# A change to a kernel

A Trainium2 kernel in raw Bass for eight cores. Each change is traced through the code before it is run; then its result is given, and at the end why.

## The inputs

From the reference program:

~~~python
D_MODEL = 1024
BATCH = 4
SEQ = 8192
DEPTH = 1
DEC_BATCH = 16
DEC_SEQ = 64
PAST_LEN = 1024
CHUNK = 64
POOL_WINDOWS = (2, 4, 8, 16)
N_POOL_GROUPS = len(POOL_WINDOWS)
POOL_WIDTH = D_MODEL // 2
POOL_GROUP_DIM = POOL_WIDTH // N_POOL_GROUPS
POOL_HIST = max(POOL_WINDOWS) - 1
GMLP_CHUNK = 128
N_GMLP_HEADS = 4
GMLP_WIDTH = D_MODEL - POOL_WIDTH
GMLP_HEAD_DIM = GMLP_WIDTH // N_GMLP_HEADS
MIX_WIDTH = POOL_WIDTH + GMLP_WIDTH
IN_WIDTH = POOL_WIDTH + 2 * GMLP_WIDTH
D_FF = 4 * D_MODEL
EPS = 1e-6
kernel_name = "hymba_pool_gmlp_stream_step"
def setup_inputs(seed: int = 0) -> dict:
    key = jax.random.key(seed)
    ks = jax.random.split(key, 16)
    f32 = jnp.float32
    nrm = lambda k, s, sc: jax.random.normal(k, s, f32) * sc
    return {
        "x_prompt": nrm(ks[0], (BATCH, SEQ, D_MODEL), 1.0),
        "x_sample": nrm(ks[1], (DEC_BATCH, DEC_SEQ, D_MODEL), 1.0),
        "state_pool": nrm(ks[2], (DEPTH, DEC_BATCH, POOL_HIST, POOL_WIDTH), 1.0),
        "norm1_g": 1.0 + nrm(ks[3], (DEPTH, D_MODEL), 0.02),
        "w_in": nrm(ks[4], (DEPTH, D_MODEL, IN_WIDTH), D_MODEL ** -0.5),
        "pool_w": nrm(ks[5], (DEPTH, N_POOL_GROUPS, POOL_GROUP_DIM, POOL_GROUP_DIM), POOL_GROUP_DIM ** -0.5),
        "pool_scale": 1.0 + nrm(ks[6], (DEPTH, POOL_WIDTH), 0.1),
        "gmlp_ws": nrm(ks[7], (DEPTH, N_GMLP_HEADS, GMLP_CHUNK, GMLP_CHUNK), GMLP_CHUNK ** -0.5),
        "gmlp_b": 1.0 + nrm(ks[8], (DEPTH, N_GMLP_HEADS, GMLP_CHUNK), 0.1),
        "w_out": nrm(ks[9], (DEPTH, MIX_WIDTH, D_MODEL), MIX_WIDTH ** -0.5),
        "norm2_g": 1.0 + nrm(ks[10], (DEPTH, D_MODEL), 0.02),
        "w_up": nrm(ks[11], (DEPTH, D_MODEL, D_FF), D_MODEL ** -0.5),
        "w_down": nrm(ks[12], (DEPTH, D_FF, D_MODEL), D_FF ** -0.5),
        "normf_g": 1.0 + nrm(ks[13], (D_MODEL,), 0.02),
    }
~~~

## The kernel

This version passes the check below. Parts that the changes do not touch are left out, as marked.

~~~python
import contextlib
import numpy as np
import concourse.bass as bass
import concourse.mybir as mybir
from concourse.bass_utils import run_bass_kernel_spmd
F32 = mybir.dt.float32
BF16 = mybir.dt.bfloat16
I32 = mybir.dt.int32
AF = mybir.ActivationFunctionType
ALU = mybir.AluOpType
NCORES = 8
D = 1024
NT = 3
TOK = NT * 128
TB = [0, 3, 6, 10, 14, 18, 22, 26, 30, 33]
UB = [0, 3] + list(range(6, 33, 2)) + [33]
NS, NU, NB = len(TB) - 1, len(UB) - 1, TB[-1]
LAST, LASTU, LASTB = NS - 1, NU - 1, NB - 1
AW = 16 + TOK
NRING = 5
NXB = 10
NHB = 3
NSTG = 2
EPS = 1e-6
RSQRT_MAGIC = 0x5f3759df
PORD = (3, 6, 2, 1, 5, 7, 4)
USES = {1: ((0, 0, 1), (1, 1, 1)), 2: ((1, 0, 1), (1, 1, -1)), 3: ((0, 1, 1), (1, 1, 1)), 4: ((0, 0, 1), (1, 0, 1)),
        5: ((0, 0, 1), (0, 1, -1)), 6: ((1, 1, 1),), 7: ((0, 0, 1),)}
COMBOS = ((3, (1, 0), (1, 1), 1), (6, (0, 0), (1, 0), 1), (1, (0, 0), (1, 1), -1), (7, (0, 1), (1, 1), 1), (4, (0, 1), (0, 0), 1))
UPO = (0, 2, 4, 6, 1, 3, 5, 7)
POOL_W = (2, 4, 8, 16)
C_INV, C_PSC, C_HIST, NCONST = 0, 64, 68, 196
def unit_of(t):
    return max(u for u in range(NU) if UB[u] <= t)
def tile_of(t):
    return max(j for j in range(NS) if TB[j] <= t)
def units_of(j):
    return [u for u in range(NU) if tile_of(UB[u]) == j]
def wide(u):
    return (UB[u + 1] - UB[u]) * 128
def chunks(u):
    return (4, 2) if wide(u) == 256 else (2, 4)
def squared(t):
    return tile_of(t) < 2 or tile_of(t) == LAST
class Sig:
    def __init__(self, name, step=1):
        self.name, self.step, self.n, self.sem, self.at = name, step, 0, None, {}
    def hit(self, *key):
        self.n += self.step
        self.at[key] = self.n
        return self.sem, self.step
class Eng:
    def __init__(self, e):
        self.e, self.seen = e, {}
    def wait_ge(self, sig, *key):
        if self.e is None:
            return
        v = sig.at[key]
        if self.seen.get(sig.name, 0) < v:
            self.e.wait_ge(sig.sem, v)
            self.seen[sig.name] = v
class Count:
    def op(self, *a, **k):
        return self
# ... lines 65 to 67 left out
def opening():
    s = [("fill", 8, None), ("g1b", 0), ("g1b", 1),
         ("sq1", 0), ("fill", 6, ("x", 0)), ("fill", 2, ("sq", 0)), ("va1", 0), ("sr1", 0), ("rc1", 0), ("ap1", 0),
         ("fill", 3, ("rs", 0)),
         ("sq1", 2), ("va1", 2), ("trp1", 0), ("sq1", 1), ("va1", 1), ("sr1", 2), ("rc1", 2), ("ap1", 2), ("sqh",),
         ("sr1", 1), ("rc1", 1), ("ap1", 1), ("fill", 6, ("sq", 2)), ("vh", 0, 0, 0), ("fill", 5, ("rs", 2)),
         ("trp1", 2), ("sq1", 4), ("fill", 2, ("rs", 1)), ("trp1", 1), ("chh",), ("cc1", 4), ("ap1", 4), ("aph",),
         ("sq1", 3), ("vh", 0, 2, 0), ("vh", 0, 1, 0), ("wi", 0, 2), ("trp1", 4), ("wi", 0, 3), ("halot",),
         ("vh", 1, 1, 0), ("halom",), ("cc1", 3), ("ap1", 3), ("wi", 0, 0), ("trp1", 3), ("pl", 0, 0), ("wi", 0, 1),
         ("sq1", 5), ("cc1", 5), ("ap1", 5),
         ("vh", 1, 1, 1), ("vh", 1, 0, 0), ("vh", 0, 0, 1), ("vh", 1, 0, 1), ("vh", 0, 1, 1), ("vh", 0, 2, 1),
         ("pl", 0, 1), ("wi", 0, 4), ("trp1", 5), ("wi", 0, 5), ("wi", 0, 6), ("vh", 1, 2, 0), ("pw",), ("gm", 0, 0),
# ... lines 80 to 83 left out
    s += [("gm", 1, k) for k in range(4)] + [("mx", 1, 0), ("wo", 0, 0, 0), ("pl", 1, 3), ("ah", 1), ("wo", 0, 0, 1), ("ap2", 0),
# ... lines 85 to 88 left out
                                             ("trp2", 2), ("wo", 1, 1, 1), ("ap2", 4), ("sq2", 4), ("wo", 1, 2, 0), ("va2", 4),
                                             ("trp2", 3), ("wo", 1, 2, 1), ("ap2", 5), ("sq2", 5), ("pup", 0, 0, 0, 0), ("va2", 5),
                                             ("trp2", 4)]
    s += [("st", q) for q in range(4)]
    s += [("pup", 0, 0, 0, m) for m in range(1, 4)] + [("pup", 0, 0, 1, 0), ("pup", 0, 0, 1, 1), ("trp2", 5),
                                                       ("pup", 0, 0, 1, 2), ("pup", 0, 0, 1, 3)]
    return s
def weave(steps, into):
    return [x for k, st in enumerate(steps) for x in [st] + into.get(k, [])]
def front(u):
    nb, t0 = UB[u + 1] - UB[u], UB[u]
    f = [[("v", u, n)] for n in range(nb)] + ([[("vc",)]] if u == LASTU else [])
    f += [[("wi", u, 0), ("wi", u, 1)], [("wi", u, 2), ("pl", u, 0), ("wi", u, 3)], [("pl", u, 1), ("wi", u, 4), ("wi", u, 5)],
          [("wi", u, 6), ("wi", u, 7), ("pl", u, 2)], [("pl", u, 3), ("ah", u)] + ([("so",)] if u == LASTU else []),
          [("gm", u, k) for k in range(4)] + [("mx", u, 0)], [("mx", u, 1), ("mx", u, 2)], [("mx", u, 3)]]
    w = []
    for n in range(nb):
        w += [[("wo", u, n, 0), ("wo", u, n, 1)] + ([("ap2", t0 + n)] if squared(t0) else []) + [("sq2", t0 + n)]]
    return f, w
def norm2(u):
    ts = range(UB[u], UB[u + 1])
    return [("va2", t) for t in ts] if squared(UB[u]) else [("ch2", u)] + [("ap2", t) for t in ts]
def xconv(u, c0, c1):
    return [[("xt", u, c), ("xc", u, c)] for c in range(c0, c1)]
def put(into, at, *lists):
    for k, x in enumerate(lists):
        into.setdefault(at + k, []).extend(x)
def pair_mid():
    s = []
    for c in range(4):
        for h in range(2):
            q = 4 * c + h
            s += [("pup", i, c, h, m) for i in range(2) for m in range(4) if (i, c) != (0, 0)] + [("rl", q + 5), ("st", q + 4)]
        for hh in range(2):
            q = 4 * c + 2 + hh
            if c < 3:
                s += [("pdn", i, c, hh, n) for i in range(2) for n in range(NT)] + [("rl", q + 5)] + ([("st", q + 4)] if q + 4 < 16 else [])
    s = [x for x in s if x != ("st", 16) and x != ("st", 17)]
    for i in range(2):
        for hh in range(2):
            s += [("pdn", i, 3, hh, n) for n in range(NT)]
            if i == 1:
                s += [("rl", 19 + hh)]
    at = {st: k for k, st in enumerate(s)}
    into = {}
    for c in range(4):
        spots = [("pdn", 0, c, 1, n) for n in range(3)] + [("pdn", 1, c, 1, n) for n in range(3)]
        if c == 3:
            spots = spots[0:1] + [("pdn", 0, 3, 1, 1), ("pdn", 0, 3, 1, 2), ("pdn", 1, 3, 0, 0), ("pdn", 1, 3, 0, 1)]
        for i in range(5):
            put(into, at[spots[i]], [("bc", c, i), ("bs", c, i)])
    a = at[("pup", 1, 0, 0, 0)]
    put(into, a, [("xt", 2, 0), ("xt", 2, 1)])
    a = at[("pdn", 0, 0, 0, 0)]
    put(into, a, [("sq1", 6)], [("sq1", 7)], [("xc", 2, 0), ("xt", 2, 2)], [("xc", 2, 1), ("xt", 2, 3)], [("ch1", 2), ("sq1", 8)], [("rb", 2), ("sq1", 9)])
    a = at[("pdn", 0, 0, 1, 0)]
    put(into, a, [], [("ch1", 3)], [("xc", 2, 2), ("xt", 3, 0)], [("rb", 3)], [("xc", 2, 3), ("xt", 3, 1)])
    spots = [k for k, st in enumerate(s) if st[0] in ("pup", "pdn")]
    k0 = spots.index(at[("pup", 0, 1, 0, 1)])
    for u in (2, 3):
        f, w = front(u)
        for part in f:
            put(into, spots[k0], part)
            k0 += 1
        k0 += 4
        for part in w:
            put(into, spots[k0], part)
            k0 += 1
        put(into, spots[k0], [("ch2", u)])
        if u == 2:
            for c in range(4):
                put(into, spots[k0 + 2 * c], [("xc", 3, c)] + ([("xt", 3, c + 2)] if c < 2 else []))
        put(into, spots[k0 + 1], [("ap2", UB[u])])
        if u == 2:
            put(into, spots[k0 + 2], [("ap2", 7)])
        k0 += 8
    put(into, at[("pdn", 0, 3, 0, 0)], [("trp2", 6), ("ap2", 9)], [("trp2", 7)], [("trp2", 8)])
    put(into, at[("pdn", 0, 3, 1, 0)], [("trp2", 9)])
    put(into, at[("pdn", 0, 3, 1, 2)], [("sqf", 0), ("sqf", 1), ("sqf", 2), ("chf", 0)])
    put(into, at[("pdn", 1, 3, 0, 0)], [("apf", 0), ("ys", 0)], [("apf", 1), ("ys", 1)], [("apf", 2), ("ys", 2)],
        [("xl", 10), ("xl", 11), ("xl", 12)], [("xt", 4, 0), ("xt", 4, 1)])
    return weave(s, into)
def period(j):
    base = 16 + 22 * (j - 2)
    s, into = [], {}
    rl = lambda q: [("rl", q + NRING)] if q + NRING < NLOADS else []
    ends = list(range(TB[j - 1], TB[j]))
    ue = units_of(j - 1)
    ups = [("up", j, m) for m in range(32)]
    put(into, 0, [("sqf", t) for t in ends[0:2]], [("sqf", t) for t in ends[2:]], [("chf", ue[0])])
    if len(ue) > 1:
        put(into, 5, [("chf", ue[1])])
    for n, t in enumerate(ends):
        put(into, 3 + n + (1 if n > 1 else 0), [("apf", t), ("ys", t)])
    if j < LAST:
        tn = [t for t in range(TB[j + 1] + 2, TB[j + 2]) if t > 12]
        un = units_of(j + 1)
        put(into, 8, [("xl", t) for t in tn])
        for u, at in ((un[0], 8), (un[1], 22)):
            ts = range(UB[u], UB[u + 1])
            put(into, at, *[[("sq1", t)] for t in ts])
            put(into, at + 2, [("ch1", u)], [("rb", u)])
        for c in range(4):
            put(into, ((8, 9, 14, 15) if j == 2 else (3, 4, 10, 11))[c], [("xc", un[0], c)] + ([("xt", un[0], c + 2)] if c < 2 else []))
        put(into, 26, [("xt", un[1], 0), ("xt", un[1], 1)])
        put(into, 17, [("ac", j, "E1", k) for k in range(2)], [("ac", j, "E1", k) for k in range(2, 4)])
        f, w = front(un[0])
        put(into, 31 - len(f), *f)
    for m in range(32):
        if m % 4 == 3:
            into.setdefault(m, []).insert(0, ("rl", base + m // 4 + NRING))
    s = weave(ups, into)
    if j == LAST:
        for kg in range(4):
            s += [("dn", j, 0, kg)] + rl(base + 8 + kg)
        return s + [("tl", n) for n in range(NT)]
    s += [("ac", j, "A21", k) for k in range(4)]
    dms = [("dm", j, p, h) for p in PORD for h in range(2)]
    into = {}
# ... lines 208 to 218 left out
    for c in range(nc):
        step = [("xc", ub, c)] + ([("xt", ub, c + 2)] if c + 2 < nc else [])
        if c < 2:
            s[s.index(("up", j, 28 + c)) + 1:s.index(("up", j, 28 + c)) + 1] = step
# ... lines 223 to 227 left out
    into[6] = fb[-3] + fb[-2] + fb[-1] + into[6]
    put(into, 3, [x for part in fb[:-8] for x in part], fb[-8] + fb[-7], fb[-6] + fb[-5] + fb[-4])
# ... lines 230 to 232 left out
    if j + 2 < NS:
        put(into, 12, [("xt", ub + 1, 0), ("xt", ub + 1, 1)])
    return s + weave(dms, into)
NLOADS = 16 + 22 * 6 + 16
def build_nc():
    nc = bass.Bass("TRN2", target_bir_lowering=False, dynamic_dma_scratch_size=8192)
    def din(name, shape, dt=F32):
        return nc.dram_tensor(name, list(shape), dt, kind="ExternalInput").ap()
    def dout(name, shape, dt=F32):
        return nc.dram_tensor(name, list(shape), dt, kind="ExternalOutput").ap()
    xall = din("xall", [NB * 128, D])
    xh = din("xh", [16, D])
    xt = din("xt", [13, 128, 8, 256])
    xtl = din("xtl", [128, 8, 128])
    consts = din("consts", [128, NCONST])
# ... lines 248 to 263 left out
    scr = nc.dram_tensor("scr", [16, 128, 8, 512], BF16, kind="Internal").ap()
    cmb = nc.dram_tensor("cmb", [8, 2, 128, 8, 512], BF16, kind="Internal").ap()
    TL = opening() + pair_mid()
# ... lines 267 to 273 left out
    with contextlib.ExitStack() as es:
        def sb(name, shape, dt):
            return es.enter_context(nc.sbuf_tensor(name, list(shape), dt))
        X = sb("X", [128, NXB, D], F32)
        XH = X[0:16, 6, :]
        HB = [sb(f"HB{j}", [128, D], BF16) for j in range(NHB)]
        HT = sb("HT", [128, 8, 256], BF16)
        H2T0 = sb("H2T0", [128, 8, 512], BF16)
        A = sb("A", [128, 4, AW], F32)
        PQ = [sb(f"PQ{j}", [128, AW], F32) for j in range(2)]
        DT = sb("DT", [128, 4, 256], BF16)
        UT = sb("UT", [128, 4, 256], BF16)
        V = sb("V", [128, 2, 512], BF16)
        S = sb("S", [128, 5, 16, 256], BF16)
        SFLAT = S[:].rearrange("p a k t -> p (a k t)")
        ST = SFLAT[:, 0:32 * TOK].rearrange("p (m t) -> p m t", t=TOK)
        S4 = S[:, 0:4, :, :].rearrange("p (f h) k t -> p f h k t", f=2)
        QUAD = {"A11": S[:, 0, :, :], "A21": S[:, 1, :, :], "A12": S[:, 2, :, :], "A22": S[:, 3, :, :], "E1": S[:, 4, :, :]}
        CB = [SFLAT[:, 12288 + 2048 * b:14336 + 2048 * b].rearrange("p (k c) -> p k c", c=512) for b in range(2)]
        G1B = SFLAT[:, 12288:14336].bitcast(F32)
        H2T = [H2T0[:, :, 0:TOK], SFLAT[:, 16384:16384 + 8 * TOK].rearrange("p (k t) -> p k t", t=TOK)]
        STG = [sb(f"STG{b}", [128, 512], F32) for b in range(NSTG)]
        VF = STG[0][:]
        HT0 = ST[:, 8:16, :]
        HTH = SFLAT[:, 0:128].rearrange("p (k t) -> p k t", t=16)
        DT0 = SFLAT[:, 14336:14336 + 4 * TOK].rearrange("p (k t) -> p k t", t=TOK)
        PWT = SFLAT[:, 15872:16384].rearrange("p (g c) -> p g c", g=4)
        ONE = SFLAT[0:1, 2304:2560].bitcast(F32)
        WIN = sb("WIN", [128, 3, 4096], BF16)
        WINC = WIN[:, 0:2, :].rearrange("p q (h k c) -> p q h k c", h=2, k=8)
        WINV = WIN[:, 2, :].rearrange("p (h k c) -> p h k c", h=2, k=8)
        WOUT = sb("WOUT", [128, 2, 8, 512], BF16)
        RING = [sb(f"RING{s}", [128, 8, 512], BF16) for s in range(NRING)]
        G1C = sb("G1C", [128, 8], F32)
        R1 = [sb(f"R1{b}", [128, 256], F32) for b in range(2)]
        T16 = R1[0][:, 0:16]
        G2B = sb("G2B", [128, D], F32)
        GFB = sb("GFB", [128, D], F32)
        WARM = sb("WARM", [1, 1], F32)
        JUNK = sb("JUNK", [128, D], BF16)
        ONES = sb("ONES", [128, 128], F32)
        DG = PQ[1]
        IDB = sb("IDB", [128, 128], BF16)
        PWF = S[:, 4, 12:16, :].rearrange("p k t -> p (k t)").bitcast(F32).rearrange("p (g c) -> p g c", g=4)
        CST = sb("CST", [128, NCONST], F32)
        PSC = CST[:, C_PSC:C_PSC + 4]
        INVC = CST[:, C_INV:C_INV + 64]
        HSA = CST[:, C_HIST:C_HIST + 128].rearrange("p (g s t) -> p g s t", s=2, t=16)
        WSMT = sb("WSMT", [128, 4, 128], BF16)
        WSMTS = sb("WSMTS", [128, 4, 128], BF16)
        BB = sb("BB", [128, 4, 128], F32)
        GT = PQ[0]
        KINDS = ("1", "2", "f", "h")
        SS = {k: sb("SS" + k, [128, 14], F32) for k in KINDS}
        RS = {k: sb("RS" + k, [128, 14], F32) for k in KINDS}
        VAR = {k: sb("VAR" + k, [128, 14], F32) for k in KINDS}
        NWT, NW2 = sb("NWT", [128, 14], F32), sb("NW2", [128, 14], F32)
        ps = es.enter_context(nc.psum_tensor("ps", [128, 8, 512], F32))
        ROW = ST[0:1, 0:6, :].rearrange("p a b -> p (a b)").bitcast(F32)
        WRAW = RING[4]
        sigs = {}
        def sig(name, step=1):
            sigs[name] = Sig(name, step)
            return sigs[name]
        P_FILL, P_G1, P_TR, P_WI, P_V, P_GM, P_WO = (sig("p_" + n) for n in ("fill", "g1", "tr", "wi", "v", "gm", "wo"))
        P_FOLD, P_HALO, P_UP, P_DN, P_DM = (sig("p_" + n) for n in ("fold", "halo", "up", "dn", "dm"))
        A_SQ, A_RT, A_HT, A_A, A_U, A_V, A_RE = (sig("a_" + n) for n in ("sq", "rt", "ht", "a", "u", "v", "re"))
        A_FOLD, A_HALO, A_Y, A_XC = (sig("a_" + n) for n in ("fold", "halo", "y", "xc"))
        D_SET, D_G1, D_BC, D_AC, D_PA, D_A, D_UF, D_RS, D_VA, D_HB, D_DT, D_AH = (sig("d_" + n) for n in ("set", "g1", "bc", "ac", "pa", "a", "uf", "rs", "va", "hb", "dt", "ah"))
        D_GT, D_MX, D_WO, D_ST, D_DN, D_Y, D_PW, D_C = (sig("d_" + n) for n in ("gt", "mx", "wo", "st", "dn", "y", "pw", "c"))
        XL = [sig(f"xl{b}", 16) for b in range(NXB)]
        XS = [sig(f"xs{b}", 16) for b in range(2)]
        YS = [sig(f"ys{b}", 16) for b in range(NXB)]
        YT = [sig(f"yt{b}", 16) for b in range(2 * NT)]
        RL = [sig(f"rl{s}", 16) for s in range(NRING)]
        RC = [sig(f"rc{s}", 16) for s in range(NRING)]
        SCS = [sig(f"scs{s}", 16) for s in range(NRING)]
        LD = {k: sig("ld_" + k, 16) for k in ("row", "g1c", "id", "xh", "w00", "w01", "w10", "w11", "w20", "w21", "cst", "pw", "wsa", "wsb",
                                              "bb", "wr0", "wr1", "wo0", "wo1", "g2", "wsc", "wsd", "gf")}
        XT = [sig(f"xt{b}", 16) for b in range(NSTG)]
        CBS = [sig(f"cbs{b}", 16) for b in range(2)]
        P_RB, A_RB, D_DG = sig("p_rb"), sig("a_rb"), sig("d_dg")
        OUT = [sig(f"out{k}", 16) for k in range(4)]
        def xb(t):
            return X[:, t % NXB, :]
        def xl(t):
            return XS[t] if t < 2 else XL[t % NXB]
        def rl(seq):
            return (RC if seq < 16 else RL)[seq % NRING]
        def hbuf(kind, *a):
            return HB[hb_of[(kind,) + a]]
        def ht(u):
            return (HT0, H2T[1])[u] if u < 2 else HT[:, :, 0:wide(u)]
        def h2t(j):
            return H2T[j] if j < 2 else H2T0[:, :, 0:(TB[j + 1] - TB[j]) * 128]
        def part(name, u):
            if u > 1:
                return {"DT": DT, "UT": UT, "MIXT": UT, "V": V}[name]
            if (name, u) == ("DT", 0):
                return DT0
            o = {"DT": (None, 16), "UT": (24, 20), "MIXT": (24, 20), "V": (4, 28)}[name][u]
            t = ST[:, o:o + 4, :]
            return t.rearrange("p a b -> p (a b)").rearrange("p (n c) -> p n c", c=512) if name == "V" else t
        def segs(u):
            if u == LASTU:
                return [(16, 0, 64), (96, 64, 64)]
            return [(16, 0, wide(u))]
        def prev(u):
            return 0 if u == 2 else u - 1
        def xrow(u):
            w = wide(u)
            return R1[u % 2][:, 0:w].rearrange("q (n t) -> q n t", t=128)
        def quads(j, m):
            if j == LAST:
                return ST[:, m, :]
            q, m4 = UPO[m // 4], m % 4
            return S4[:, q % 2, :, (q // 2) * 4 + m4, :]
        def shaped(j, o):
            return o[:, 0:TOK] if j == LAST else o.rearrange("p (h t) -> p h t", h=2)
        LHS = {3: "A11", 6: "E1", 2: "A21", 1: "E1", 5: "A11", 7: "A12", 4: "A22"}
        NEED = {3: None, 6: "E1", 2: "A21", 1: "E1b", 5: "A11", 7: "A12", 4: None}
        def sources(seq):
            gi, q = divmod(seq - 16, 22)
            if gi < 6 and q < 8:
                return [(slice(0, 8), scr[UPO[q]], ("s", UPO[q]))]
            if gi < 6:
                p, h = PORD[(q - 8) // 2], (q - 8) % 2
                if p in (2, 5):
                    o, kk = (8, 0) if p == 2 else (12, 4)
                    return [(slice(4 * r, 4 * r + 4), scr[o + 2 * h + r][:, kk:kk + 4, :], ("s", o + 2 * h + r)) for r in range(2)]
                return [(slice(0, 8), cmb[p, h], ("c", p, 2 * h + 1))]
            q = seq - 148
            return [(slice(0, 8), scr[q], ("s", q))]
        def src_of(seq):
            c, r = divmod(seq, 4)
            return (w_up[2 * c + r], 2 * c + r) if r < 2 else (w_down[r - 2, c], 8 + (r - 2) * 4 + c)
        stored = {src_of(q)[1]: q for q in range(16)}
        combo_at = {p: i for i, (p, _, _, _) in enumerate(COMBOS)}
        def slot_users(seq):
            if seq < 16:
                c, r = divmod(seq, 4)
                if r < 2:
                    return [(P_UP, ("p", 1, c, r, 3)), (SCS[seq % NRING], (src_of(seq)[1],))]
                return [(P_DN, ("p", 1, c, r - 2, NT - 1)), (SCS[seq % NRING], (src_of(seq)[1],)), (D_BC, (c, 4))]
            gi, q = divmod(seq - 16, 22)
            if gi < 6:
                return [(P_UP, (gi + 2, 4 * q + 3))] if q < 8 else [(P_DM, (gi + 2, PORD[(q - 8) // 2], (q - 8) % 2))]
            q = seq - 148
            return [(P_UP, (LAST, 4 * q + 3))] if q < 8 else [(P_DN, (LAST, (q - 8) // 4, (q - 8) % 4, NT - 1))]
        bank_of = {}
        def mlp_done(t):
            j = tile_of(t)
            return (D_DN, ("p", j, 3, 1, t - TB[j])) if j < 2 else (D_PA, (j, PORD[-1]))
        def pe_program(e, x):
            free = [(b, None) for b in range(8)]
            def take(key, evac):
                b, last = free.pop(0)
                if last is not None:
                    e.wait_ge(last[0], *last[1])
                bank_of[key] = b
                open_[key] = (b, evac)
                return ps[:, b, :]
            def bank(key):
                return ps[:, bank_of[key], :]
            def close(key):
                free.append(open_.pop(key))
            open_ = {}
            def win_ready(p, h):
                e.wait_ge(LD[f"w{p}{h}"], 0)
            def ht_ready(u, n):
                if u < 2:
                    e.wait_ge(A_HT, 1, UB[u] + n)
                else:
                    e.wait_ge(A_XC, u, chunks(u)[0] - 1)
            def h2_ready(j):
                for t in range(TB[j], TB[j + 1]):
                    e.wait_ge(A_HT, 2, t)
            fills = 0
            for st in TL:
                k = st[0]
                if k == "fill":
                    e.wait_ge(D_SET, "zero")
                    if st[2] is not None:
                        what, t = st[2]
                        if what == "x":
# ... lines 459 to 463 left out
                    for _ in range(st[1]):
                        o = take(("fill", fills), (P_FILL, (fills,)))
                        x.matmul(o[:, 0:TOK], lhsT=H2T0[:, 0, 0:128], rhs=H2T0[:, 0, 0:TOK], start=True,
                                 stop=True).then_inc(*P_FILL.hit(fills))
                        close(("fill", fills))
                        fills += 1
                elif k == "g1b":
# ... lines 471 to 473 left out
                    o = take(st, (D_G1, (h,)))
                    x.matmul(o, lhsT=ONE[:], rhs=ROW[:, h * 512:h * 512 + 512], start=True, stop=True).then_inc(*P_G1.hit(h))
                    close(st)
                elif k in ("trp1", "trp2"):
# ... lines 478 to 481 left out
                    for c in range(8):
                        ins = x.transpose(out=o[:, c * 128:(c + 1) * 128], in_=hbuf(f"ap{kind}", t)[:, c * 128:(c + 1) * 128],
                                          identity=IDB[:])
                    ins.then_inc(*P_TR.hit(kind, t))
                    close(st)
                elif k == "halot":
                    e.wait_ge(D_HB, "aph")
                    o = take(st, (A_HT, (0, 0))).bitcast(BF16)
                    for c in range(8):
                        ins = x.transpose(out=o[:, c * 16:(c + 1) * 16], in_=hbuf("aph")[0:16, c * 128:(c + 1) * 128],
                                          identity=IDB[0:16, 0:16])
                    ins.then_inc(*P_TR.hit(0, 0))
                    close(st)
# ... lines 495 to 519 left out
                    for h in range(h0, h1):
                        win_ready(2, h)
                    ht_ready(u, n)
                    key = ("v", u, n)
                    o = take(key, (A_V, (u, n))) if h0 == 0 else bank(key)
                    for c in range(8):
                        ins = x.matmul(o[:, h0 * 256:h1 * 256].rearrange("p (h c) -> p h c", c=256),
                                       lhsT=ht(u)[:, c, n * 128:(n + 1) * 128], rhs=WINV[:, h0:h1, c, :], start=(c == 0), stop=(c == 7))
                    if h1 == 2:
                        ins.then_inc(*P_V.hit(u, n))
                        close(key)
                elif k == "rb":
                    u = st[1]
                    w = wide(u)
                    e.wait_ge(D_SET, "ones")
                    e.wait_ge(D_DG, u)
                    o = take(st, (A_RB, (u,)))
                    x.matmul(o[:, 0:w], lhsT=ONES[:], rhs=DG[:, 0:w], start=True, stop=True).then_inc(*P_RB.hit(u))
                    close(st)
                elif k == "gm":
                    u, q = st[1:]
                    nb = wide(u) // 128
                    for n in range(nb):
                        e.wait_ge(A_V, u, n)
                    e.wait_ge(LD["wsa"], 0)
                    e.wait_ge(LD["wsb"], 0)
                    if u == LASTU:
                        e.wait_ge(LD["wsc"], 0)
                        e.wait_ge(LD["wsd"], 0)
                        e.wait_ge(D_C, "vcast")
                    o = take(st, (D_GT, (u, q)))
                    for n in range(nb):
                        wm = WSMTS if UB[u] + n == LASTB else WSMT
                        ins = x.matmul(o[:, n * 128:(n + 1) * 128], lhsT=part("V", u)[:, n, q * 128:(q + 1) * 128], rhs=wm[:, q, :],
                                       start=True, stop=True)
                    ins.then_inc(*P_GM.hit(u, q))
                    close(st)
                elif k == "fold":
# ... lines 558 to 560 left out
                    o = take(st, (A_FOLD, (hh, q)))
                    x.matmul(o, lhsT=PWT[:, q, :], rhs=WRAW[:, hh * 4 + q, :], start=True, stop=True).then_inc(*P_FOLD.hit(hh, q))
                    close(st)
                elif k == "wo":
# ... lines 565 to 574 left out
                    close(st)
                elif k == "pup":
                    i, c, half, m4 = st[1:]
                    h2_ready(i)
# ... lines 579 to 656 left out
        def tail_pieces(n):
            return [(0, 512)] if n < NT - 1 else [(0, 256), (256, 512)]
        def act_program(e, x):
            def bank(key):
                return ps[:, bank_of[key], :]
            junk = [0]
            def square(kind, t, src, width, *key):
                p = src.shape[0]
                if junk[0]:
                    e.wait_ge(A_SQ, "j", junk[0])
                x.activation(out=JUNK[0:p, 0:width], in_=src, func=AF.Square,
                             accum_out=SS[kind][0:p, t:t + 1]).then_inc(*A_SQ.hit(*key))
                junk[0] += 1
                A_SQ.at[("j", junk[0])] = A_SQ.n
            e.wait_ge(D_SET, "one")
            x.dma_start(out=PWF[:, 0, :], in_=ident[:, :]).then_inc(*LD["id"].hit(0))
            x.activation(out=WARM[:], in_=ONE[0:1, 0:1], func=AF.Sqrt).then_inc(*A_RT.hit("warm"))
            for st in TL:
                k = st[0]
                if k == "sq1":
                    t = st[1]
                    e.wait_ge(xl(t), t)
# ... lines 679 to 721 left out
                            e.wait_ge(P_UP, "p", 0, 3, 1, 3)
                        else:
                            e.wait_ge(P_UP, j - 1, 31)
                    x.activation(out=dst[:, :, n * 128:n * 128 + 128],
                                 in_=bank(st).bitcast(BF16)[:, 0:1024].rearrange("p (k t) -> p k t", t=128),
                                 func=AF.Copy).then_inc(*A_HT.hit(kind, t))
                elif k == "halot":
                    e.wait_ge(P_TR, 0, 0)
                    x.activation(out=HTH[:], in_=bank(st).bitcast(BF16)[:, 0:128].rearrange("p (k t) -> p k t", t=16),
                                 func=AF.Copy).then_inc(*A_HT.hit(0, 0))
                elif k == "halom":
                    e.wait_ge(P_HALO, 0)
                    x.activation(out=A[:, :, 0:16], in_=bank(st)[:, 0:64].rearrange("p (m t) -> p m t", t=16),
                                 func=AF.Copy).then_inc(*A_HALO.hit(0))
                elif k == "rb":
                    u = st[1]
                    e.wait_ge(P_RB, u)
                    if u > 3:
                        e.wait_ge(D_UF, u - 2, 3)
                    x.activation(out=R1[u % 2][:, 0:wide(u)], in_=bank(st)[:, 0:wide(u)], func=AF.Copy).then_inc(*A_RB.hit(u))
                elif k == "xc":
                    u, c = st[1:]
                    kc, w = chunks(u)[1], wide(u)
                    e.wait_ge(LD["g1c"], 0)
                    e.wait_ge(XT[c % NSTG], u, c)
                    e.wait_ge(P_WI, prev(u), 7)
                    e.wait_ge(P_V, prev(u), wide(prev(u)) // 128 - 1)
                    for i in range(kc):
                        ch = c * kc + i
                        ins = x.activation(out=HT[:, ch, 0:w], in_=STG[c % NSTG][:, i * w:i * w + w], func=AF.Copy, scale=G1C[:, ch:ch + 1])
                    ins.then_inc(*A_XC.hit(u, c))
                elif k == "wi":
                    u, m = st[1:]
                    if u >= 2:
                        if m >= 4:
                            e.wait_ge(D_UF, u, m - 4)
                            e.wait_ge(P_WO, prev(u), wide(prev(u)) // 128 - 1, 1)
                            x.activation(out=UT[:, m - 4, 0:wide(u)], in_=bank(st)[:, 0:wide(u)],
# ... lines 760 to 785 left out
                elif k == "fold":
                    hh, q = st[1], st[2]
                    e.wait_ge(P_FOLD, hh, q)
                    x.activation(out=WOUT[:, hh, q, :], in_=bank(st), func=AF.Copy).then_inc(*A_FOLD.hit(hh, q))
                elif k == "pup":
                    i, c, half, m4 = st[1:]
                    blk = (c % 2) * 16 + i * 8 + half * 4 + m4
# ... lines 793 to 827 left out
        def dve_program(e, x):
            def bank(key):
                return ps[:, bank_of[key], :]
            def newton(kind, c0, c1, names):
                VR, Y = VAR[kind][:, c0:c1], RS[kind][:, c0:c1]
# ... lines 833 to 840 left out
                    x.tensor_tensor(out=N1, in0=Y, in1=Y, op=ALU.mult).then_inc(*D_C.hit("now"))
                    e.wait_ge(D_C, "now")
                    x.scalar_tensor_tensor(out=N2, in0=N1, scalar=-0.5, in1=VR, op0=ALU.mult, op1=ALU.mult).then_inc(*D_C.hit("now"))
# ... lines 844 to 848 left out
                for nm in names[1:]:
                    D_RS.at[nm] = D_RS.n
            def newton_col(kind, t):
                c = t % NXB
# ... lines 853 to 861 left out
                    x.scalar_tensor_tensor(out=N2, in0=Y, scalar=VH, in1=Y, op0=ALU.mult, op1=ALU.mult).then_inc(*D_C.hit("now"))
                    e.wait_ge(D_C, "now")
                    ins = x.scalar_tensor_tensor(out=Y, in0=N2, scalar=1.5, in1=Y, op0=ALU.add, op1=ALU.mult)
                    if r < 2:
                        ins.then_inc(*D_C.hit("now"))
                ins.then_inc(*D_RS.hit(kind, t))
            def hb_free(st):
                at = hb_seq.index(st)
                if at >= NHB:
                    old = hb_seq[at - NHB]
                    if old[0] == "aph":
                        e.wait_ge(P_TR, 0, 0)
                    else:
                        e.wait_ge(P_TR, int(old[0][2]), old[1])
            def down_add(t, ps_, c0, c1):
                e.wait_ge(D_RS, "2", t)
                return x.scalar_tensor_tensor(out=xb(t)[:, c0:c1], in0=ps_, scalar=RS["2"][:, t % NXB:t % NXB + 1], in1=xb(t)[:, c0:c1],
                                              op0=ALU.mult, op1=ALU.add)
            prev_mx[0] = dg_last[0] = None
            x.memset(H2T0[:, 0:1, :], 0.0).then_inc(*D_SET.hit("zero"))
            x.memset(ONE[:], 1.0).then_inc(*D_SET.hit("one"))
            x.memset(ONES[:], 1.0).then_inc(*D_SET.hit("ones"))
            x.memset(WSMT[:], 0.0).then_inc(*D_SET.hit("wsm"))
            x.memset(WSMTS[:], 0.0).then_inc(*D_SET.hit("wsms"))
            x.memset(SS["h"][:], 0.0).then_inc(*D_SET.hit("ssh"))
            e.wait_ge(LD["id"], 0)
            x.tensor_copy(out=IDB[:], in_=PWF[:, 0, :]).then_inc(*D_SET.hit("id"))
            for st in TL:
                k = st[0]
                if k == "g1b":
                    h = st[1]
                    e.wait_ge(P_G1, h)
                    x.tensor_copy(out=G1B[:, h * 512:(h + 1) * 512], in_=bank(st)).then_inc(*D_G1.hit(h))
                elif k in ("va1", "va2"):
                    kind, t = k[2], st[1]
                    e.wait_ge(A_SQ, kind, t)
# ... lines 898 to 912 left out
                elif k == "wi" and st[1] >= 2:
                    u, m = st[1:]
                    w = wide(u)
                    src = bank(st)
                    e.wait_ge(P_WI, u, m)
                    e.wait_ge(A_RB, u)
                    if m < 4:
                        e.wait_ge(D_AH, u - 1)
                        if u < LASTU:
                            ins = x.tensor_tensor(out=A[:, m, 16:16 + w].rearrange("p (n t) -> p n t", t=128),
                                                  in0=src[:, 0:w].rearrange("p (n t) -> p n t", t=128), in1=xrow(u), op=ALU.mult)
                        else:
                            for (acol, tok0, ln) in segs(u):
                                ins = x.tensor_tensor(out=A[:, m, acol:acol + ln], in0=src[:, tok0:tok0 + ln],
                                                      in1=R1[u % 2][:, tok0:tok0 + ln], op=ALU.mult)
                        ins.then_inc(*D_A.hit(u, m))
                    else:
                        v3 = src[:, 0:w].rearrange("p (n t) -> p n t", t=128)
                        x.tensor_tensor(out=v3, in0=v3, in1=xrow(u), op=ALU.mult).then_inc(*D_UF.hit(u, m - 4))
                elif k == "rb":
                    u = st[1]
                    n, c0 = wide(u) // 128, UB[u] % NXB
                    e.wait_ge(D_RS, "1", UB[u + 1] - 1)
                    e.wait_ge(D_SET, "id")
                    e.wait_ge(D_C, "now")
                    x.tensor_tensor(out=DG[:, 0:n * 128].rearrange("p (n t) -> p n t", n=n), in0=IDB[:].unsqueeze(1).to_broadcast([128, n, 128]),
                                    in1=RS["1"][:, c0:c0 + n].unsqueeze(2).to_broadcast([128, n, 128]), op=ALU.mult).then_inc(*D_DG.hit(u))
                    dg_last[0] = u
                elif k == "bc":
                    c, i = st[1:]
                    n = 5 * c + i
                    p, a, b, sign = COMBOS[i]
                    for hh in range(2):
                        e.wait_ge(rl(4 * c + 2 + hh), 4 * c + 2 + hh)
                    if n < 2:
                        e.wait_ge(P_WO, 0, NT - 1, 1)
                        e.wait_ge(D_HB, "ap1", 5)
                    else:
                        e.wait_ge(CBS[n % 2], *divmod(n - 2, 5))
                    sl = [RING[(4 * c + 2 + hh) % NRING][:, 4 * f:4 * f + 4, :] for hh, f in (a, b)]
                    x.tensor_tensor(out=CB[n % 2], in0=sl[0], in1=sl[1], op=ALU.add if sign > 0 else ALU.subtract).then_inc(*D_BC.hit(c, i))
                elif k == "ac":
                    j, name, q = st[1:]
                    dst, a, b = {"E1": ("E1", "A21", "A11"), "A21": ("A21", "A21", "A22"), "E1b": ("E1", "A11", "A22"),
                                 "A11": ("A11", "A11", "A12"), "A12": ("A12", "A12", "A22")}[name]
# ... lines 958 to 990 left out
                elif k == "chh":
                    e.wait_ge(A_SQ, "h", 0)
                    newton("h", 0, 1, [("h", 0)])
                elif k in ("ch1", "ch2", "chf"):
                    kind, u = k[2], st[1]
                    ts = range(UB[u], UB[u + 1])
# ... lines 997 to 1031 left out
                elif k == "pw":
                    e.wait_ge(LD["pw"], 0)
                    e.wait_ge(LD["cst"], 0)
                    for q in range(4):
                        x.tensor_scalar(out=PWT[:, q, :], in0=PWF[:, q, :], scalar1=PSC[:, q:q + 1], scalar2=None,
                                        op0=ALU.mult).then_inc(*D_PW.hit(q))
                elif k == "pl":
                    u, q = st[1], st[2]
                    e.wait_ge(A_A if u < 2 else D_A, u, q)
                    if u == 0:
                        e.wait_ge(A_HALO, 0)
                        e.wait_ge(LD["cst"], 0)
                    else:
                        e.wait_ge(D_AH, u - 1)
                        if u > 1:
                            e.wait_ge(P_WO, prev(u), wide(prev(u)) // 128 - 1, 1)
                    if prev_mx[0] is not None:
                        e.wait_ge(D_MX, *prev_mx[0])
                    if dg_last[0] is not None:
                        e.wait_ge(P_RB, dg_last[0])
                    W = 160 if u == LASTU else 16 + wide(u)
                    cur, sh = A[:, q, :], 1
                    for lvl in range(q + 1):
                        lo = 2 * sh - 1
                        dst = PQ[lvl % 2]
                        e.wait_ge(D_C, "now")
                        x.tensor_tensor(out=dst[:, lo:W], in0=cur[:, lo:W], in1=cur[:, lo - sh:W - sh],
                                        op=ALU.add).then_inc(*D_C.hit("now"))
                        cur = dst
                        sh *= 2
                    e.wait_ge(D_C, "now")
                    dt = part("DT", u)
                    if u == 0:
                        x.scalar_tensor_tensor(out=dt[:, q, :], in0=cur[:, 16:16 + TOK], scalar=1.0 / POOL_W[q], in1=A[:, q, 16:16 + TOK],
                                               op0=ALU.mult, op1=ALU.subtract).then_inc(*D_C.hit("now"))
                        x.tensor_tensor(out=T16, in0=cur[:, 16:32], in1=INVC[:, q * 16:(q + 1) * 16],
                                        op=ALU.mult).then_inc(*D_C.hit("now"))
# ... lines 1069 to 1086 left out
                elif k == "vc":
                    e.wait_ge(A_V, LASTU, 0)
                    x.tensor_copy(out=V[:, 0, :], in_=VF).then_inc(*D_C.hit("vcast"))
                    D_C.at[("now",)] = D_C.n
                elif k == "mx":
                    u, q = st[1], st[2]
# ... lines 1093 to 1097 left out
                    e.wait_ge(D_C, "now")
                    if prev_mx[0] is not None:
                        e.wait_ge(D_MX, *prev_mx[0])
                    if npr > 0:
                        ins = x.tensor_tensor(out=GT[:, 0:npr * 128].rearrange("p (n c) -> p n c", c=128),
                                              in0=src[:, 0:npr * 128].rearrange("p (n c) -> p n c", c=128),
                                              in1=BB[:, q, :].unsqueeze(1).to_broadcast([128, npr, 128]), op=ALU.add)
                    if npr < nb:
                        ins = x.tensor_tensor(out=GT[:, npr * 128:nb * 128].rearrange("p (n c) -> p n c", c=64),
                                              in0=src[:, npr * 128:nb * 128].rearrange("p (n c) -> p n c", c=64),
                                              in1=BB[:, q, 0:64].unsqueeze(1).to_broadcast([128, 2, 64]), op=ALU.add)
                    ins.then_inc(*D_GT.hit(u, q))
                    e.wait_ge(D_GT, u, q)
                    e.wait_ge(A_U, u, q)
                    ut = part("UT", u)[:, q, 0:wide(u)]
                    x.tensor_tensor(out=ut, in0=GT[:, 0:wide(u)], in1=ut, op=ALU.mult).then_inc(*D_MX.hit(u, q))
                    prev_mx[0] = (u, q)
                elif k == "wo":
                    u, n, hh = st[1:]
# ... lines 1117 to 1122 left out
                    x.tensor_tensor(out=xb(t)[:, hh * 512:(hh + 1) * 512], in0=bank(st), in1=xb(t)[:, hh * 512:(hh + 1) * 512],
                                    op=ALU.add).then_inc(*D_WO.hit(u, n, hh))
                elif k == "pup":
                    i, c, half, m4 = st[1:]
                    blk = (c % 2) * 16 + i * 8 + half * 4 + m4
# ... lines 1128 to 1155 left out
                elif k == "tl":
# ... lines 1157 to 1159 left out
                    S = SS[kd]
                    pieces = tail_pieces(n)
                    e.wait_ge(A_SQ, "t", n, 0)
                    x.tensor_tensor(out=xb(t)[:, 0:512], in0=xb(t)[:, 0:512], in1=GFB[:, 0:512], op=ALU.mult).then_inc(*D_C.hit("now"))
                    x.tensor_scalar(out=S[:, 10:11], in0=S[:, 10:11], scalar1=D * EPS, scalar2=None, op0=ALU.add).then_inc(*D_C.hit("now"))
                    for pi, (c0, c1) in enumerate(pieces):
                        e.wait_ge(P_DN, "tl", n, pi)
                        down_add(t, bank(("tl", n, pi))[:, 0:c1 - c0], 512 + c0, 512 + c1).then_inc(*D_DN.hit("tl", n, pi))
                        if pi + 1 < len(pieces):
                            e.wait_ge(A_SQ, "t", n, 1 + pi)
                            e.wait_ge(D_C, "now")
                            x.tensor_tensor(out=S[:, 10:11], in0=S[:, 10:11], in1=S[:, 11 + pi:12 + pi], op=ALU.add).then_inc(*D_C.hit("now"))
                    lc = 10 + len(pieces)
                    e.wait_ge(A_SQ, "t", n, len(pieces))
                    e.wait_ge(D_C, "now")
                    x.tensor_scalar(out=VAR[kd][:, 10:11], in0=S[:, lc:lc + 1], scalar1=S[:, 10:11], scalar2=1.0 / D, op0=ALU.add,
                                    op1=ALU.mult).then_inc(*D_VA.hit("t", n))
                    e.wait_ge(A_RT, "t", n)
                    x.reciprocal(out=RS[kd][:, 10:11], in_=RS[kd][:, 10:11]).then_inc(*D_RS.hit("t", n))
                    e.wait_ge(D_RS, "t", n)
                    x.scalar_tensor_tensor(out=xb(t)[:, 512:1024], in0=xb(t)[:, 512:1024], scalar=RS[kd][:, 10:11], in1=GFB[:, 512:1024],
                                           op0=ALU.mult, op1=ALU.mult).then_inc(*D_Y.hit(t))
        prev_mx, dg_last = [None], [None]
        def pool_program(e, x):
            def load(dst, src, name):
                x.dma_start(out=dst, in_=src).then_inc(*LD[name].hit(0))
            def win(p, h):
                load(WIN[:, p, h * 2048:h * 2048 + 2048], w_in[p, h], f"w{p}{h}")
            def xload(t):
                x.dma_start(out=xb(t), in_=xall[t * 128:(t + 1) * 128, :]).then_inc(*xl(t).hit(t))
            def ring(seq):
                x.dma_start(out=RING[seq % NRING][:], in_=src_of(seq)[0]).then_inc(*rl(seq).hit(seq))
            xload(2)
            win(2, 0)
            load(XH, xh[:, :], "xh")
            xload(4)
            win(0, 1)
            xload(3)
            win(0, 0)
            win(2, 1)
# ... lines 1200 to 1225 left out
            for st in TL:
                k = st[0]
                if k == "rl" and st[1] < 16:
# ... lines 1229 to 1234 left out
                    ring(seq)
                elif k == "xt":
                    u, c = st[1:]
                    nch, kc = chunks(u)
                    if c >= NSTG:
                        e.wait_ge(A_XC, u, c - NSTG)
                    elif u > 2:
                        e.wait_ge(A_XC, u - 1, chunks(u - 1)[0] - NSTG + c)
                    src = xtl if u == LASTU else xt[u - 2]
                    x.dma_start(out=STG[c % NSTG][:, 0:kc * wide(u)].rearrange("p (k t) -> p k t", k=kc),
                                in_=src[:, c * kc:c * kc + kc, :]).then_inc(*XT[c % NSTG].hit(u, c))
# ... lines 1246 to 1261 left out
        def sp_program(e, x):
# ... lines 1263 to 1297 left out
            for s in YS:
                if s.n:
                    e.wait_ge(s, list(s.at)[-1][0])
            for s in YT + OUT:
                e.wait_ge(s, 0)
        nfill = sum(st[1] for st in TL if st[0] == "fill")
        for program in (pe_program, act_program, dve_program, pool_program, sp_program):
            program(Eng(None), Count())
        for s in sigs.values():
            s.n = 0
            s.sem = es.enter_context(nc.semaphore(s.name))
        block = es.enter_context(nc.Block())
        @block.tensor
        def _(x):
            pe_program(Eng(x), x)
        @block.scalar
        def _(x):
            act_program(Eng(x), x)
        @block.vector
        def _(x):
            dve_program(Eng(x), x)
        @block.gpsimd
        def _(x):
            pool_program(Eng(x), x)
        @block.sync
        def _(x):
            sp_program(Eng(x), x)
    return nc
_NC_CACHE = {}
def kernel(x_prompt, x_sample, state_pool, norm1_g, w_in, pool_w, pool_scale, gmlp_ws, gmlp_b,
# ... lines 1328 to 1332 left out
    B, S, _ = x_prompt.shape
    half = S // 2
    if "nc" not in _NC_CACHE:
        _NC_CACHE["nc"] = build_nc()
    nc = _NC_CACHE["nc"]
    cc = np.ascontiguousarray
    def cols(w, n):
        w = np.asarray(w, f32)[0]
        return cc(w.reshape(8, 128, n, 512).transpose(2, 1, 0, 3))
# ... lines 1342 to 1363 left out
    for c in range(NCORES):
# ... lines 1365 to 1375 left out
        m["xall"] = cc(xall)
        m["xt"] = cc(xall[768:4096].reshape(13, 256, 8, 128).transpose(0, 3, 2, 1))
        m["xtl"] = cc(xall[4096:].reshape(128, 8, 128).transpose(2, 1, 0))
        m["xh"] = cc(x_prompt[b, half - 16:half]) if hf == 1 else np.zeros((16, D), f32)
# ... lines 1380 to 1399 left out
~~~

## The check

Each version is built for the chip and then run in the instruction-level simulator with its race detector on. The run must end, and the outputs must be finite and agree with the reference within bounds. A version can fail by a data race, a semaphore race, a deadlock, NaN or inf, wrong values, a read of memory that it has not written, or a refusal by the build. The simulator fills memory that was never written with NaN and refuses most reads of bytes that still belong to an earlier tile. The race detector takes semaphore waits and drains, with what follows from them, as order. Queue order serves between TensorE's matmuls and transposes, except in the row-tile case below; on another engine it does not order a compute instruction's write after an earlier compute instruction's read, whatever the distance. It also counts as data races, when nothing orders them, two engines on one PSUM bank and 32-partition quadrant, reads included; two matmuls from different row tiles of one tiling mode into one bank and quadrant; and two Pool instructions in which different Q7 cores both read or both write the same 16 partitions, the cores being counted from each operand's start partition. A wait on an engine's compute instruction covers its earlier compute instructions. Most reads of SBUF or PSUM bytes last written under another tensor's name are refused, padding included.

## Change 1, to the kernel above

~~~diff
--- before.py
+++ after.py
@@ -140,9 +140,10 @@
     a = at[("pup", 1, 0, 0, 0)]
     put(into, a, [("xt", 2, 0), ("xt", 2, 1)])
     a = at[("pdn", 0, 0, 0, 0)]
-    put(into, a, [("sq1", 6)], [("sq1", 7)], [("xc", 2, 0), ("xt", 2, 2)], [("xc", 2, 1), ("xt", 2, 3)], [("ch1", 2), ("sq1", 8)], [("rb", 2), ("sq1", 9)])
+    put(into, a, [("sq1", 6)], [("sq1", 7)], [("xc", 2, 0), ("xt", 2, 2)], [("xc", 2, 1), ("xt", 2, 3)], [("ch1", 2), ("sq1", 8)], [("dg", 2), ("sq1", 9)])
     a = at[("pdn", 0, 0, 1, 0)]
-    put(into, a, [], [("ch1", 3)], [("xc", 2, 2), ("xt", 3, 0)], [("rb", 3)], [("xc", 2, 3), ("xt", 3, 1)])
+    put(into, a, [], [("ch1", 3)], [("xc", 2, 2), ("xt", 3, 0), ("rb", 2)], [], [("xc", 2, 3), ("xt", 3, 1)])
+    put(into, at[("pup", 0, 1, 0, 1)], [], [], [], [("dg", 3)], [], [], [], [("rb", 3)])
     spots = [k for k, st in enumerate(s) if st[0] in ("pup", "pdn")]
     k0 = spots.index(at[("pup", 0, 1, 0, 1)])
     for u in (2, 3):
@@ -187,7 +188,7 @@
         for u, at in ((un[0], 8), (un[1], 22)):
             ts = range(UB[u], UB[u + 1])
             put(into, at, *[[("sq1", t)] for t in ts])
-            put(into, at + 2, [("ch1", u)], [("rb", u)])
+            put(into, at + 2, [("ch1", u)], [("dg", u)], [], [], [], [("rb", u)])
         for c in range(4):
             put(into, ((8, 9, 14, 15) if j == 2 else (3, 4, 10, 11))[c], [("xc", un[0], c)] + ([("xt", un[0], c + 2)] if c < 2 else []))
         put(into, 26, [("xt", un[1], 0), ("xt", un[1], 1)])
@@ -929,7 +930,7 @@
                     else:
                         v3 = src[:, 0:w].rearrange("p (n t) -> p n t", t=128)
                         x.tensor_tensor(out=v3, in0=v3, in1=xrow(u), op=ALU.mult).then_inc(*D_UF.hit(u, m - 4))
-                elif k == "rb":
+                elif k == "dg":
                     u = st[1]
                     n, c0 = wide(u) // 128, UB[u] % NXB
                     e.wait_ge(D_RS, "1", UB[u + 1] - 1)
~~~

### Trace

1. Hunks in order.
 - `pair_mid`, first put: `("rb", 2)` becomes `("dg", 2)`.
 - `pair_mid`, second put: `("rb", 3)` leaves this place and `("rb", 2)` enters one slot earlier. A new put at `("pup", 0, 1, 0, 1)` adds `("dg", 3)` at offset 3 and `("rb", 3)` at offset 7.
 - `period`: `dg` at offset 1 after `ch1`, `rb` four indices later.
 - `dve_program`: the branch writing `DG` (= `PQ[1]`), hitting `D_DG` and setting `dg_last[0]` now answers to `dg`. The PE and ACT `rb` branches keep their name.

2. Does every wait still have a key? `D_DG.hit(u)` runs once per unit in the dry pass, and PE `rb` waits `D_DG, u`. `P_RB` and `A_RB` are still hit at `rb`. `Eng(None).wait_ge` returns before any lookup. Keys close.

3. Indices of `s` in `pair_mid`. c=0: `pup 1,0,0` 0-3, rl/st 4-5, `pup 1,0,1` 6-9, rl/st 10-11, `pdn` 12-17, rl/st 18-19, `pdn` 20-25, rl/st 26-27. c=1: `pup 0,1,0` 28-31, `pup 1,1,0` 32-35, `rl` 36, `st` 37, `pup 0,1,1` from 38. So `dg 2` sits at 17, `rb 2` at 22, `dg 3` at 29+3=32, `rb 3` at 36.

4. Is `DG` overwritten between `dg 2` and `rb 2`? Only `pl` writes `PQ[1]` otherwise, and indices 17-22 hold no `pl`. Unit 2's first `wi` comes at 31, after `rb 2`, so `A_RB, 2` can be met there. This pair is sound.

5. What lies between `dg 3` and `rb 3`? `k0` starts at the spot of index 29. `front(2)` has nb=2, hence ten parts: `v` at 29 and 30, `wi 0,1` at 31, `wi 2, pl 0, wi 3` at 32, `pl 1, wi 4, wi 5` at 33, `wi 6, wi 7, pl 2` at 34, `pl 3, ah` at 35. The `dg` put ran earlier, so index 32 weaves to `pup 1,1,0,0`, `dg 3`, `wi 2`, `pl 0`, `wi 3`. All four `pl` of unit 2 fall inside the window.

6. Do those `pl` corrupt `DG`? `pl` does `if dg_last[0] is not None: e.wait_ge(P_RB, dg_last[0])`, and `dg_last[0]` is 3 by then. Data is guarded: DVE stops at `pl(2,0)` until PE has done `rb 3`. No race; the question becomes whether PE can get to `rb 3`.

7. PE takes banks with `free.pop(0)` and returns them with `free.append`, so eight banks rotate first in, first out. The PE `wi` branch is left out, as are the bodies of `pup`; the common take/close form is assumed, one bank per step, since a pup of width 384 does not share a 512-column bank. Takes after `dg 3`: T0 `wi 2`, T1 `wi 3`, T2 `pup` (33), T3 `wi 4`, T4 `wi 5`, T5 `pup` (34), T6 `wi 6`, T7 `wi 7`, T8 `pup` (35), T9 `rb 3`.

8. T8 reuses T0's bank: its reader is the DVE `wi(2,2)` multiply, which precedes `pl 0` on DVE, so it passes. T9 reuses T1's bank, `wi(2,3)`. For u>=2 and m<4 the printed ACT branch acts only for m>=4; the reader is DVE, ending in `ins.then_inc(*D_A.hit(u, m))`. That instruction follows `pl(2,0)` on the in-order DVE stream. A bank held open longer would shorten the rotation and stall PE sooner.

9. The cycle: PE at `rb 3` waits for `wi(2,3)`'s evacuation; DVE is at `pl(2,0)` waiting `P_RB, 3`. The Trainium skill gives VectorE a strict FIFO, so `wi(2,3)` cannot pass. ACT offers no way out: its `wi(2,4)` waits `D_UF, 2, 0`, also behind `pl 0`.

10. `period`, briefly. For the second unit, `dg` is at 22+3=25 and `rb` at 29. The front of `un[0]` spans 21-30, with `pl 1, wi 4, wi 5` at 25 behind `dg`. DVE again holds at `pl 1`. PE then takes `wi 4`, `wi 5`, `up 26`, `wi 6`, `wi 7`, `up 27`, `up 28`, `gm 0`; `gm 1` reuses `wi 4`'s bank, whose evacuation needs `D_UF` from behind `pl 1`. The same cycle recurs. For the first unit, `dg` 11 and `rb` 15 enclose no printed `pl` from this front.

11. Weighing: operands of the moved write are unchanged and ordering on `DG` is protected, so a race ranks low. The protecting wait itself closes a cycle in `pair_mid`, independent of timing, and in each later steady period. The remaining doubt is the unseen bank handling of `wi` and `pup`, where the first cycle closes with exactly one take to spare. Forecast: the run stops in deadlock at `rb 3`.

Verdict before the run: it deadlocks (chance of passing: 6 in 100).

### Result

The version deadlocked.

~~~text
DeadlockException: Deadlock detected!
simulate(): machine quiescent with 5 timeline(s) still parked — deadlock:
  Core 0: PE waits for DVE, DVE waits for PE.
  Core 0: PE is stuck at I-1126 (EventSemaphore, just before kernel.py:538): d_a (Sem128) is 3 and must be >= 4. DVE I-9772 (TensorTensor, kernel.py:923) would add 1, but comes 6 instructions after I-9766, where DVE is stuck; 52 more instructions would add to it.
  Core 0: DVE is stuck at I-9766 (EventSemaphore, just before kernel.py:1059): p_rb (Sem213) is 1 and must be >= 2. PE I-1127 (Matmult, kernel.py:538) would add 1, but comes 1 instruction after I-1126, where PE is stuck; 12 more instructions would add to it.
  Core 0: SP is stuck at I-13490 (EventSemaphore, just before kernel.py:1274): rc0 (Sem176) is 32 and must be >= 48. PL I-13227 (DMACopy, kernel.py:1192) would add 16, but comes 2 instructions after I-13225, where PL is stuck; 1 more instruction would add to it.
  Core 0: PL is stuck at I-13225 (EventSemaphore, just before kernel.py:1192): p_up (Sem109) is 24 and must be >= 32. PE I-1137 (Matmult, kernel.py:584) would add 1, but comes 11 instructions after I-1126, where PE is stuck; 263 more instructions would add to it.
  Core 0: ACT is stuck at I-8036 (EventSemaphore, just before kernel.py:760): d_uf (Sem129) is 0 and must be >= 1. DVE I-9783 (TensorTensor, kernel.py:932) would add 1, but comes 17 instructions after I-9766, where DVE is stuck; 55 more instructions would add to it.
~~~

## Trying a fix

Steps 5, 8 and 9 found this fault: `d_a` 3 of 4 is `wi(2,3)` missing, and `p_rb` 1 of 2 holds `pl(2,0)` for `rb 3`. Step 10 found the same cycle for the second unit in `period`, so both placements need repair.

~~~diff
--- before.py
+++ after.py
@@ -143,6 +143,6 @@
     put(into, a, [("sq1", 6)], [("sq1", 7)], [("xc", 2, 0), ("xt", 2, 2)], [("xc", 2, 1), ("xt", 2, 3)], [("ch1", 2), ("sq1", 8)], [("dg", 2), ("sq1", 9)])
     a = at[("pdn", 0, 0, 1, 0)]
-    put(into, a, [], [("ch1", 3)], [("xc", 2, 2), ("xt", 3, 0), ("rb", 2)], [], [("xc", 2, 3), ("xt", 3, 1)])
-    put(into, at[("pup", 0, 1, 0, 1)], [], [], [], [("dg", 3)], [], [], [], [("rb", 3)])
+    put(into, a, [], [("ch1", 3)], [("xc", 2, 2), ("xt", 3, 0), ("rb", 2)], [("dg", 3)], [("xc", 2, 3), ("xt", 3, 1)])
+    put(into, at[("pup", 0, 1, 0, 0)], [("rb", 3)])
     spots = [k for k, st in enumerate(s) if st[0] in ("pup", "pdn")]
     k0 = spots.index(at[("pup", 0, 1, 0, 1)])
@@ -189,5 +189,5 @@
             ts = range(UB[u], UB[u + 1])
             put(into, at, *[[("sq1", t)] for t in ts])
-            put(into, at + 2, [("ch1", u)], [("dg", u)], [], [], [], [("rb", u)])
+            put(into, at + 2, [("ch1", u)], [("dg", u)], *([[]] * (3 if u == un[0] else 0)), [("rb", u)])
         for c in range(4):
             put(into, ((8, 9, 14, 15) if j == 2 else (3, 4, 10, 11))[c], [("xc", un[0], c)] + ([("xt", un[0], c + 2)] if c < 2 else []))
~~~

`dg 3` at 23 and `rb 3` at 28 enclose no `pl`; the DVE step for the `pdn` at 23 likely waits for PE work after `rb 2`, protecting `DG`. In `period`, the second `rb` moves to 26. `pl 1` still waits for it, but its eighth earlier bank take is `wi 1`, already evacuated. The first unit keeps its four-slot gap. The remaining risk is hidden bank handling or a `DG` ordering in left-out lines; passing is likely. Chance of passing: 87 in 100.

The patched version passed the check.

The run confirms that the two placements together build, finish and agree with the reference; it was not run on a chip. The patch cures the fault. It gives up three slots of the gap for the second unit in `period`, where `pl 1` still stands between `dg` and `rb`, and `dg 3` returns to the old place of `rb 3`. The `period` hunk was not tested alone; the `DG` ordering and the bank count rest partly on left-out lines.

## Why change 1 failed

The rule comes from the code: DVE and PE each run `TL` in order, and a wait must not need a signal that its signaller can reach only after a step behind that same wait. The earlier kernel had one `rb` step for both engines, so no `pl` lay between the write of `DG` and its matmul.

A chip would hang too: the semaphore waits are in the program, and the Trainium skill's page on debugging hangs lists unsatisfiable waits as a cause.

The trace in hindsight. The forecast was right. Steps 7 to 9 decided it. Step 11 is false in "with exactly one take to spare": `rb 3` is the eighth take after `wi(2,3)` and there is none to spare, since with one take fewer it would reuse the bank of `wi(2,2)`, already evacuated. The indices 17, 22, 32, 36 and, in `period`, 25 and 29 recount correctly.

Step 7 assumed one bank per take for the left-out `wi` and `pup` bodies; the result agrees at `rb 3`. Step 10's recurrence in `period` was never reached by a run and partly rests on left-out lines. The patched version moves that `rb` from 29 to 26, so its pass does not show whether 29 would have deadlocked.

To carry over. When a produce-and-consume step is split in an unrolled schedule, list the steps now between the halves that wait for the consumer. Then check every wait that the consumer's engine must pass before it gets there, those for reused banks included: none may need work that stands behind one of the listed steps.
